# Expert-output read-back before the final combine: an added two-part load for the 64-row tail tile

A Trainium2 kernel in raw Bass, reviewed for correctness before it was run.

## The reference

~~~python
import jax, jax.numpy as jnp
from jax import lax
import numpy as np
D_MODEL = 1024
BATCH = 1
SEQ = 512
DEPTH = 1
DEC_BATCH = 8
DEC_SEQ = 8
PAST_LEN = 4096
PAGE_SIZE = 128
D_MIX = D_MODEL
D_A = D_MIX // 2
D_B = D_MIX - D_A
GROUP_DIM = 64
N_GROUPS_A = D_A // GROUP_DIM
N_GROUPS_B = D_B // GROUP_DIM
CONV_A = 3
CONV_B = 31
IN_COLS = 3 * D_A + 2 * D_B
N_EXPERT_GROUPS = 4
EXPERTS_PER_GROUP = 8
N_EXPERTS = N_EXPERT_GROUPS * EXPERTS_PER_GROUP
TOP_K_FINE = 2
D_EXPERT = D_MODEL // 4
RMS_EPS = 1e-6
LN_EPS = 1e-5
kernel_name = "hymba_conv_hier_moe_step"
def _rmsnorm(x, g):
    xf = x.astype(jnp.float32)
    y = xf * lax.rsqrt(jnp.mean(xf * xf, axis=-1, keepdims=True) + RMS_EPS)
    return (y * g.astype(jnp.float32)).astype(x.dtype)
def _layernorm(x, g, b):
    xf = x.astype(jnp.float32)
    mu = jnp.mean(xf, axis=-1, keepdims=True)
    var = jnp.mean(jnp.square(xf - mu), axis=-1, keepdims=True)
    y = (xf - mu) * lax.rsqrt(var + LN_EPS)
    return (y * g.astype(jnp.float32) + b.astype(jnp.float32)).astype(x.dtype)
def _causal_dwconv(u_pad, w):
    c = u_pad.shape[-1]
    return lax.conv_general_dilated(
        u_pad, w[:, None, :].astype(u_pad.dtype), window_strides=(1,), padding='VALID',
        dimension_numbers=('NWC', 'WIO', 'NWC'), feature_group_count=c)
def _hier_moe(h, w_coarse, b_coarse, w_fine, b_fine, w_gate, w_up, w_down):
    n, t_len, d = h.shape
    t = h.reshape(n * t_len, d)
    coarse_logits = (t @ w_coarse).astype(jnp.float32) + b_coarse.astype(jnp.float32)
    coarse_prob = jax.nn.softmax(coarse_logits, axis=-1)
    grp = jnp.argmax(coarse_logits, axis=-1)
    p_grp = jnp.take_along_axis(coarse_prob, grp[:, None], axis=-1)
    fine_logits = jnp.einsum('td,gde->tge', t, w_fine).astype(jnp.float32) + b_fine.astype(jnp.float32)
    fine_sel = jnp.take_along_axis(fine_logits, grp[:, None, None], axis=1)[:, 0]
    top_v, top_i = lax.top_k(fine_sel, TOP_K_FINE)
    p_exp = jax.nn.softmax(top_v, axis=-1) * p_grp
    expert_idx = grp[:, None] * EXPERTS_PER_GROUP + top_i
    combine = jnp.sum(jax.nn.one_hot(expert_idx, N_EXPERTS, dtype=jnp.float32) * p_exp[..., None], axis=1)
    out = jnp.zeros((n * t_len, d), jnp.float32)
    for e in range(N_EXPERTS):
        hid = jax.nn.silu(t @ w_gate[e]) * (t @ w_up[e])
        out = out + combine[:, e:e + 1] * (hid @ w_down[e]).astype(jnp.float32)
    return out.astype(h.dtype).reshape(n, t_len, d)
def _layer(x, prev_a, prev_b, g_mix, w_in, conv_a_w, conv_b_w, conv_b_bias, ln_g, ln_b, w_out,
           g_ffn, w_coarse, b_coarse, w_fine, b_fine, w_gate, w_up, w_down):
    h = _rmsnorm(x, g_mix)
    proj = h @ w_in
    b_a = proj[..., :D_A]
    c_a = proj[..., D_A:2 * D_A]
    v_a = proj[..., 2 * D_A:3 * D_A]
    v_b = proj[..., 3 * D_A:3 * D_A + D_B]
    g_b = proj[..., 3 * D_A + D_B:]
    u_pad = jnp.concatenate([prev_a.astype(x.dtype), c_a * v_a], axis=1)
    z_a = b_a * _causal_dwconv(u_pad, conv_a_w)
    new_a = u_pad[:, -(CONV_A - 1):]
    g_pad = jnp.concatenate([prev_b.astype(x.dtype), v_b * jax.nn.sigmoid(g_b)], axis=1)
    z_b = _causal_dwconv(g_pad, conv_b_w) + conv_b_bias
    z_b = jax.nn.silu(_layernorm(z_b, ln_g, ln_b))
    new_b = g_pad[:, -(CONV_B - 1):]
    x = x + jnp.concatenate([z_a, z_b], axis=-1) @ w_out
    x = x + _hier_moe(_rmsnorm(x, g_ffn), w_coarse, b_coarse, w_fine, b_fine, w_gate, w_up, w_down)
    return x, new_a, new_b
def setup_inputs(seed: int = 0) -> dict:
    key = jax.random.key(seed)
    ks = jax.random.split(key, 24)
    f32 = jnp.float32
    nrm = lambda k, shape, s: jax.random.normal(k, shape, f32) * s
    return {
        "x_prompt": nrm(ks[0], (BATCH, SEQ, D_MODEL), 1.0),
        "x_sample": nrm(ks[1], (DEC_BATCH, DEC_SEQ, D_MODEL), 1.0),
        "state_conv_a": nrm(ks[2], (DEPTH, DEC_BATCH, CONV_A - 1, D_A), 1.0),
        "state_conv_b": nrm(ks[3], (DEPTH, DEC_BATCH, CONV_B - 1, D_B), 1.0),
        "g_mix": 1.0 + nrm(ks[4], (DEPTH, D_MODEL), 0.02),
        "w_in": nrm(ks[5], (DEPTH, D_MODEL, IN_COLS), D_MODEL ** -0.5),
        "conv_a_w": nrm(ks[6], (DEPTH, CONV_A, D_A), CONV_A ** -0.5),
        "conv_b_w": nrm(ks[7], (DEPTH, CONV_B, D_B), CONV_B ** -0.5),
        "conv_b_bias": nrm(ks[8], (DEPTH, D_B), 0.02),
        "ln_g": 1.0 + nrm(ks[9], (DEPTH, D_B), 0.02),
        "ln_b": nrm(ks[10], (DEPTH, D_B), 0.02),
        "w_out": nrm(ks[11], (DEPTH, D_MIX, D_MODEL), D_MIX ** -0.5),
        "g_ffn": 1.0 + nrm(ks[12], (DEPTH, D_MODEL), 0.02),
        "w_coarse": nrm(ks[13], (DEPTH, D_MODEL, N_EXPERT_GROUPS), D_MODEL ** -0.5),
        "b_coarse": nrm(ks[14], (DEPTH, N_EXPERT_GROUPS), 0.01),
        "w_fine": nrm(ks[15], (DEPTH, N_EXPERT_GROUPS, D_MODEL, EXPERTS_PER_GROUP), D_MODEL ** -0.5),
        "b_fine": nrm(ks[16], (DEPTH, N_EXPERT_GROUPS, EXPERTS_PER_GROUP), 0.01),
        "w_gate": nrm(ks[17], (DEPTH, N_EXPERTS, D_MODEL, D_EXPERT), D_MODEL ** -0.5),
        "w_up": nrm(ks[18], (DEPTH, N_EXPERTS, D_MODEL, D_EXPERT), D_MODEL ** -0.5),
        "w_down": nrm(ks[19], (DEPTH, N_EXPERTS, D_EXPERT, D_MODEL), D_EXPERT ** -0.5),
        "g_final": 1.0 + nrm(ks[20], (D_MODEL,), 0.02),
    }
def reference(x_prompt, x_sample, state_conv_a, state_conv_b, g_mix, w_in, conv_a_w, conv_b_w,
              conv_b_bias, ln_g, ln_b, w_out, g_ffn, w_coarse, b_coarse, w_fine, b_fine,
              w_gate, w_up, w_down, g_final):
    xp, xs = x_prompt, x_sample
    na_p, nb_p, na_s, nb_s = [], [], [], []
    for l in range(DEPTH):
        params = (g_mix[l], w_in[l], conv_a_w[l], conv_b_w[l], conv_b_bias[l], ln_g[l], ln_b[l],
                  w_out[l], g_ffn[l], w_coarse[l], b_coarse[l], w_fine[l], b_fine[l],
                  w_gate[l], w_up[l], w_down[l])
        zero_a = jnp.zeros((xp.shape[0], CONV_A - 1, D_A), xp.dtype)
        zero_b = jnp.zeros((xp.shape[0], CONV_B - 1, D_B), xp.dtype)
        xp, a_p, b_p = _layer(xp, zero_a, zero_b, *params)
        xs, a_s, b_s = _layer(xs, state_conv_a[l], state_conv_b[l], *params)
        na_p.append(a_p); nb_p.append(b_p); na_s.append(a_s); nb_s.append(b_s)
    y_prompt = _rmsnorm(xp, g_final)
    y_sample = _rmsnorm(xs, g_final)
    new_conv_a_prompt = jnp.stack(na_p, axis=0)
    new_conv_b_prompt = jnp.stack(nb_p, axis=0)
    new_conv_a_sample = jnp.stack(na_s, axis=0)
    new_conv_b_sample = jnp.stack(nb_s, axis=0)
    return (y_prompt, y_sample, new_conv_a_prompt, new_conv_b_prompt, new_conv_a_sample, new_conv_b_sample)
_drawn_inputs = setup_inputs
def setup_inputs(seed=0):
    import zlib
    import numpy as np
    out = dict(_drawn_inputs(seed))
    spreads = {}
    factors = {'conv_b_bias': 3.144,
     'ln_g': 8.981,
     'ln_b': 3.759,
     'b_coarse': 11.549,
     'b_fine': 13.663,
     'g_final': 25.722,
     'g_ffn': 3.09}
    for name, (base, spread) in spreads.items():
        noise = np.random.default_rng([zlib.crc32(name.encode()), seed]).standard_normal(out[name].shape)
        drawn = base * np.exp(spread * noise) if base else spread * noise
        out[name] = __import__('jax').numpy.asarray(drawn.astype(out[name].dtype))
    for name, factor in factors.items():
        out[name] = (out[name] * factor).astype(out[name].dtype)
    return out
~~~

## The kernel before

This version passed the check below.

Parts that the change does not touch are left out, as marked.

~~~python
import concourse.bass as bass
from concourse import mybir
from contextlib import ExitStack
D = 1024
P = 128
KC = D // P
SEQ = 512
NS, SL = 8, 8
NTOK = SEQ + NS * SL
NT = (NTOK + P - 1) // P
TROWS = [min(P, NTOK - t * P) for t in range(NT)]
CUT = [slice(0, 2 * P), slice(2 * P, NTOK)]
LEN = [2 * P, NTOK - 2 * P]
DA = 512
CC = DA // P
KA, KB = 3, 31
HA, HB = KA - 1, KB - 1
UA = HA + SEQ + NS * (HA + SL)
UB = HB + SEQ + NS * (HB + SL)
SA, SB = HA + SEQ, HB + SEQ
WA, WB = HA + SL, HB + SL
NG, EG = 4, 8
NE = NG * EG
F = 256
T = 64
NSLOT = 6
WR = 2 * NG + NE
NEVER = -3.0e38
NPAIR = NE // 2
NBLK = NPAIR + NE + (2 * NTOK - NE * (T // 2 + 1)) // T
NIDX = NBLK + 4
PAD = 2048
QR = NS * HB // 2
XN_DVE = 4
BY_PE = (1, 3)
FINISH = (0, 2, 1, 4, 3)
RMS_EPS, LN_EPS = 1e-6, 1e-5
def build_step(nc, a, out):
    fp32, bf16, fp16 = mybir.dt.float32, mybir.dt.bfloat16, mybir.dt.float16
    i32, u32 = mybir.dt.int32, mybir.dt.uint32
    ALU = mybir.AluOpType
    ACT = mybir.ActivationFunctionType
    AX = mybir.AxisListType
    y_prompt, y_sample, na_p, nb_p, na_s, nb_s = out
    ctx = ExitStack()
    with ctx:
        def sb(name, shape, dt=fp32):
            return ctx.enter_context(nc.sbuf_tensor(name, shape, dt))
        def sem(name):
            return ctx.enter_context(nc.semaphore(name))
        h2_dram = nc.dram_tensor("h2_rows", (NTOK, D), fp32, kind="Internal").ap()
        y_dram = nc.dram_tensor("y_rows", (2 * NTOK, D), fp32, kind="Internal").ap()
        y_half = y_dram.rearrange("r (h d) -> (r h) d", h=2)
        PART = KC * F
        RX = sb("region_x", [P, NT * D])
        RH = sb("region_h", [P, NT * D])
        RW = sb("region_w", [P, 5 * KC * DA])
        SLOT0 = sb("slot0", [P, 3 * PART])
        ub_t = sb("ub", [P, CC * UB])
        ua_t = sb("ua", [P, CC * UA])
        z_t = sb("z", [P, KC * NTOK])
        x_in = RX[:, :].rearrange("p (t d) -> p t d", t=NT)
        hT = RH[:, 0:KC * NTOK].rearrange("p (k n) -> p k n", k=KC)
        x1 = RH[:, :].rearrange("p (t d) -> p t d", t=NT)
        SEC = KC * DA
# ... lines 66 to 78 left out
        sqj = z_t[:, 2 * D:3 * D]
        st = [RX[:, i * NTOK:(i + 1) * NTOK] for i in range(5)]
        tA = RX[:, 5 * NTOK:5 * NTOK + UA]
        tB = RX[:, 5 * NTOK + UA:5 * NTOK + 2 * UA]
        rs = RX[:, 5 * NTOK + 2 * UA:6 * NTOK + 2 * UA]
        conv_odd = rs[:, 0:SEQ]
        conv_prod = slot_dn[0][:, 0:NS * SL * KB]
        sq = ub_t[:, 0:CC * NTOK].rearrange("p (c n) -> p c n", c=CC)
        x1T = RX[:, 0:D].rearrange("p (k n) -> p k n", k=KC)
        h2 = RX[:, D:3 * D].rearrange("p (b d) -> p b d", b=2)
# ... lines 89 to 93 left out
        hidT = ua_t[:, 2 * P:3 * P]
        yg = [[(SLOT0 if k == 0 else RW)[:, t * D:(t + 1) * D] for t in range(NT)] for k in range(2)]
        ident = sb("ident", [P, P])
        lnmean = sb("lnmean", [P, P])
# ... lines 98 to 120 left out
        RTW = 900
# ... lines 122 to 131 left out
        PAIRS, ODD, LASTP, ORDER = NE + 1, NE + 2, NE + 3, NE + 4
        ENDS = ORDER + NE
        BITS = 6
# ... lines 135 to 137 left out
        NCON = 18 + 2 * CC
        NP = KB + KA + 3
# ... lines 140 to 144 left out
        ps = [ctx.enter_context(nc.psum_tensor(f"bank{i}", [P, 512], fp32)) for i in range(8)]
# ... lines 146 to 204 left out
        s_ranked = sem("s_ranked")
        s_again = sem("s_again")
        s_place, s_placed, s_placel = sem("s_place"), sem("s_placed"), sem("s_placel")
        s_ab = sem("s_ab")
        s_inv = sem("s_inv")
        s_tab = sem("s_tab")
        s_route = sem("s_route")
        s_gi = sem("s_gi")
        s_si = sem("s_si")
        s_sl = sem("s_sl")
        s_stage = sem("s_stage")
        s_gath = [sem(f"s_gath{b}") for b in range(2)]
        s_xt_ps = sem("s_xt_ps")
        s_xt = sem("s_xt")
        s_gu = sem("s_gu")
        s_silu = sem("s_silu")
        s_hid = sem("s_hid")
        s_hT_ps = sem("s_hT_ps")
        s_hidT = sem("s_hidT")
        s_down = sem("s_down")
        s_yc = sem("s_yc")
        s_ysc = [sem(f"s_ysc{b}") for b in range(2)]
        s_mv = sem("s_mv")
        s_wexp = [[sem(f"s_wexp{i}_{n}") for n in ("gate", "up", "down")] for i in range(NSLOT)]
        s_yg = [[sem(f"s_yg{k}_{t}") for t in range(NT)] for k in range(2)]
        s_sq3 = sem("s_sq3")
        s_fin1, s_fin = sem("s_fin1"), sem("s_fin")
        s_rstd3, s_diag, s_comb = sem("s_rstd3"), sem("s_diag"), sem("s_comb")
        s_sqhalf, s_eps3 = sem("s_sqhalf"), sem("s_eps3")
        s_norm = [sem(f"s_norm{t}") for t in range(NT)]
        s_out = sem("s_out")
        at = [0]
        def col(n):
            at[0] += n
            return rt[:, at[0] - n:at[0]]
        iota32, iotaq, rplace = col(NE), col(NBLK), col(P)
        iota16, groupof = col(NPAIR), col(NE)
        expert_at, pair_at = iota32, iota16
        row_f = col(2 * NT)
        halfp = col(1)
        pgr, ngm, w12 = col(NT), col(NT), col(2 * NT)
        sbase = col(NE)
        ends = col(NE)
        pick2 = col(4 * NE)
        v8 = col(8 * NT)
        e4, barred, masked, dlt = col(NG * NT), col(NE), col(NE), col(NT)
        evens = col(NE)
        low32, sgn, sgnq, lower = col(2 * NT), col(2 * NT), col(2 * NT), col(2 * NT)
        rankf, rplf = col(2 * NT), col(2 * NT)
        blkf = col(2 * NT)
        assert at[0] <= RTW
        ati = [0]
        def coli(n):
            ati[0] += n
            return rti[:, ati[0] - n:ati[0]]
        ranki, rpl, qrel = coli(2 * NT), coli(2 * NT), coli(2 * NT)
        pari, pairu = rtu[:, 0:2 * NT], rtu[:, 2 * NT:4 * NT]
        counti, nbi = coli(NE), coli(NE)
        nblki, pairi, parti, rowi = coli(1), coli(1), coli(1), coli(2 * NT)
        ohr = ua_t[:, 0:NT * P].bitcast(fp16).rearrange("p (i r) -> p i r", i=2 * NT)
        ohe = ua_t[:, NT * P:NT * P + 2 * NT * NE].rearrange("p (i e) -> p i e", e=NE)
        ohp = ua_t[:, NT * P + 2 * NT * NE:NT * P + 3 * NT * NE].rearrange("p (i m) -> p i m", m=NPAIR)
        ohq = z_t[:, 2 * PART:2 * PART + NT * NBLK].bitcast(fp16).rearrange("p (i q) -> p i q", i=2 * NT)
        vrow, vge = [z_t[:, 2 * PART + (NT + i) * NBLK:2 * PART + (NT + i + 1) * NBLK] for i in range(2)]
        def two(v, t):
            return v[:, 2 * t:2 * t + 2]
        early = ps[7][:, 64 + 6 * NE:64 + 7 * NE]
        def ranks(t):
            bank = 6 + min(t, NT - 1) % 2
            return ps[bank][:, 64 + t * NE:64 + (t + 1) * NE]
        def place_rows(engine, t):
            for i in (2 * t, 2 * t + 1):
                ins = engine.tensor_scalar(ohr[:, i, :], rplace, rplf[:, i:i + 1], row_f[:, i:i + 1],
                                           ALU.is_equal, ALU.mult)
            return ins
        lgv = lg[:, :].rearrange("p (t n) -> p t n", t=NT)
        wrv = wr[:, :].rearrange("p (k n) -> p k n", k=KC)
        def sample(ap, start, width, lo, n):
            return ap[:, start:start + NS * width].rearrange("p (s w) -> p s w", s=NS)[:, :, lo:lo + n]
        block = ctx.enter_context(nc.Block())
        @block.sync
        def _(sp):
            xp, xs = a["x_prompt"][0], a["x_sample"].rearrange("s l d -> (s l) d")
            def rows_of(t):
                return xp[t * P:(t + 1) * P, :] if t < NT - 1 else xs[:, :]
            def load_x(t):
                sp.dma_start(x_in[0:TROWS[t], t, :], rows_of(t)).then_inc(s_x[t], 16)
            cols = {"b": 0, "c": 1, "va": 2, "vb": 3, "gb": 4}
            w_in = a["w_in"][0].rearrange("(k p) n -> p k n", p=P)
            def load_vb(lo, hi, done):
                sp.dma_start(sec["vb"][:, lo:hi, :], w_in[:, lo:hi, cols["vb"] * DA:(cols["vb"] + 1) * DA]).then_inc(done, 16)
            for t in range(2):
                load_x(t)
            load_vb(0, KC // 2, s_w0)
            for t in range(2, NT - 1):
                load_x(t)
            load_vb(KC // 2, KC, s_w["vb"])
            def load_section(n):
                sp.dma_start(sec[n], w_in[:, :, cols[n] * DA:(cols[n] + 1) * DA]).then_inc(s_w[n], 16)
            load_section("gb")
            load_x(NT - 1)
            r = 0
            for name, n in (("conv_b_w", KB), ("conv_a_w", KA)):
                sp.dma_start(prow[r:r + n, :], a[name][0]).then_inc(s_par, 16)
                r += n
            for name in ("conv_b_bias", "ln_g", "ln_b"):
                sp.dma_start(prow[r:r + 1, :], a[name]).then_inc(s_par, 16)
                r += 1
            sp.dma_start(sa_rows[:, :], a["state_conv_a"][0].rearrange("s j c -> (s j) c")).then_inc(s_par, 16)
            hb = a["state_conv_b"][0].rearrange("s j c -> (s j) c")
            for i in range(2):
                sp.dma_start(sb_rows[0:QR, i * DA:(i + 1) * DA], hb[i * QR:(i + 1) * QR, :]).then_inc(s_par, 16)
            for n in ("c", "va", "b"):
                load_section(n)
            parts = (a["w_gate"][0].rearrange("e (p k) f -> p e (k f)", k=KC),
                     a["w_up"][0].rearrange("e (p k) f -> p e (k f)", k=KC),
                     a["w_down"][0].rearrange("e (p c) d -> p e (c d)", c=F // P))
            def load_part(i, part, e):
                dst = slot_dn[i] if part == 2 else slot_gu[i][:, part * PART:(part + 1) * PART]
                sp.dma_start(dst, parts[part][:, bass.ds(e, 1), :].rearrange("p e n -> p (e n)"))\
                  .then_inc(s_wexp[i][part], 16)
            def load_expert(i, e):
                for part in range(3):
                    load_part(i, part, e)
            for part in range(2):
                load_part(0, part, 0)
            sp.dma_start(wrv[:, :, 0:NG], a["w_coarse"][0].rearrange("(k p) g -> p k g", p=P)).then_inc(s_rp, 16)
            for g in range(NG):
                sp.dma_start(wrv[:, :, 2 * NG + g * EG:2 * NG + (g + 1) * EG],
                             a["w_fine"][0, g].rearrange("(k p) e -> p k e", p=P)).then_inc(s_rp, 16)
            sp.dma_start(rbias[:, 0:NG], a["b_coarse"].to_broadcast([P, NG])).then_inc(s_rp, 16)
            sp.dma_start(rbias[:, 2 * NG:WR],
                         a["b_fine"].rearrange("l g e -> l (g e)").to_broadcast([P, NE])).then_inc(s_rp, 16)
            sp.wait_ge(s_chunk, 2 * CC)
            sp.dma_start(w_out_sb, a["w_out"][0].rearrange("(k p) n -> p k n", p=P)).then_inc(s_wout, 16)
            sp.wait_ge(s_chunk, 5 * CC)
            for t in range(NT):
                sp.dma_start(x1[0:TROWS[t], t, :], rows_of(t)).then_inc(s_xr, 16)
            sp.wait_ge(s_cb, 1)
            load_part(0, 2, 0)
            load_expert(1, 1)
            load_expert(2, 2)
            sp.wait_ge(s_za, CC)
            sp.wait_ge(s_zn, 2 * CC)
            load_part(5, 1, 5)
            load_part(5, 2, 5)
            sp.wait_ge(s_o, NT)
            load_expert(3, 3)
            sp.wait_ge(s_h2, NT)
            load_part(4, 0, 4)
            load_part(4, 1, 4)
            load_part(4, 2, 4)
            for i in range(2):
                sp.wait_ge(s_h2d[i], 16 * ((NT + 1 - i) // 2))
            sp.wait_ge(s_x1t, 2 * NT)
            sp.wait_ge(s_gath[0], 16)
            load_part(5, 0, 5)
            sp.wait_ge(s_tab, 1)
            def reload(it, i):
                e = sp.value_load(bound[0:1, bass.ds(it * NSLOT + (i + ORDER), 1)], min_val=0, max_val=NE - 1)
                last = sp.value_load(bound[0:1, bass.ds(it * NSLOT + (i + 1 - NSLOT), 1)],
                                     min_val=1, max_val=NBLK)
                for part in range(3):
                    if part == 0:
                        sp.wait_ge(s_gu, last)
                    if part == 2:
                        sp.wait_ge(s_down, last)
                    load_part(i, part, e)
            with sp.Fori(1, NE // NSLOT) as it:
                for i in range(NSLOT):
                    reload(it, i)
            for i in range(NE % NSLOT):
                reload(NE // NSLOT, i)
            pairs = sp.value_load(bound[0:1, PAIRS:PAIRS + 1], min_val=NPAIR // 2, max_val=NBLK // 2)
            odd = sp.value_load(bound[0:1, ODD:ODD + 1], min_val=0, max_val=1)
            sp.wait_ge(s_ysc[1], pairs * 16)
            sp.wait_ge(s_ysc[0], (pairs + odd) * 16)
            for t, k in ((0, 0), (0, 1), (2, 0), (1, 0), (2, 1), (1, 1), (4, 0), (4, 1), (3, 0), (3, 1)):
                sp.dma_start(yg[k][t][0:TROWS[t], :], y_dram[k * NTOK + t * P:k * NTOK + t * P + TROWS[t], :])\
                  .then_inc(s_yg[k][t], 16)
            for t in FINISH:
                dst = y_prompt[0, t * P:(t + 1) * P, :] if t < NT - 1 else y_sample.rearrange("s l d -> (s l) d")
                sp.wait_ge(s_norm[t], 1)
                sp.dma_start(dst, x1[0:TROWS[t], t, :]).then_inc(s_out, 16)
            sp.wait_ge(s_hout, 16 * 5)
            sp.wait_ge(s_out, 16 * NT)
        @block.scalar
        def _(act):
            def rms(at, n, t, squared, done):
                act.wait_ge(squared, t + 1)
                nc.scalar.activation(small[0:n, at + 24 + t:at + 25 + t], small[0:n, at + t:at + t + 1], ACT.Sqrt,
                                     scale=1.0 / D, bias=eps_rms[0:n, :]).then_inc(done, 1)
            for i, name in enumerate(("g_mix", "g_ffn")):
                act.dma_start(grow[i * KC:(i + 1) * KC, :], a[name][0].rearrange("(k p) -> k p", p=P)).then_inc(s_gmix, 16)
            act.wait_ge(s_eps, 1)
            nc.scalar.activation(small[:, 62:63], eps_rms, ACT.Sqrt)
            for t in range(NT):
                act.wait_ge(s_x[t], 16)
                if t:
                    act.wait_ge(s_sq1, t)
                n = TROWS[t]
                nc.scalar.activation(sqj[0:n, :], x_in[0:n, t, :], ACT.Square,
                                     accum_out=small[0:n, t:t + 1]).then_inc(s_sq1, 1)
                rms(0, n, t, s_sq1, s_rms1)
            for t in range(XN_DVE, NT):
                n = TROWS[t]
                act.wait_ge(s_rstd1, t - XN_DVE + 1)
                act.wait_ge(s_xT, t - 1)
                nc.scalar.activation(xn[0:n, t % 2, :], x_in[0:n, t, :], ACT.Copy, scale=small[0:n, 24 + t:25 + t])\
                  .then_inc(s_xn, 1)
            def evac(i, bank, dst, func):
                act.wait_ge(s_chunk, i + 1)
                for j in range(2):
                    ins = nc.scalar.activation(dst[:, CUT[j]], ps[2 * bank + j][:, 0:LEN[j]], func)
                ins.then_inc(s_evac, 1)
            def states():
                act.wait_ge(s_const, NCON)
                act.wait_ge(s_pT, 1)
                nc.scalar.activation(par[:, :], ps[4][:, 0:CC * NP], ACT.Copy)
                for c in range(CC):
                    nc.scalar.activation(sample(ua[:, c, :], SA, WA, 0, HA),
                                         ps[4][:, 256 + c * NS * HA:256 + (c + 1) * NS * HA].rearrange("p (s j) -> p s j", s=NS),
                                         ACT.Copy)
                    ins = nc.scalar.activation(sample(ub[:, c, :], SB, WB, 0, HB),
                                               ps[6 + c // 2][:, (c % 2) * NS * HB:(c % 2 + 1) * NS * HB]
                                               .rearrange("p (s j) -> p s j", s=NS), ACT.Copy)
                ins.then_inc(s_hist, 1)
            act.wait_ge(s_xn, NT)
            for c in range(CC):
                if c:
                    act.wait_ge(s_ub, c)
                evac(2 * c, 0, st[0], ACT.Copy)
                if c == 0:
                    nc.scalar.activation(small[:, 63:64], eps_rms, ACT.Sigmoid)
                evac(2 * c + 1, 1, st[1], ACT.Sigmoid)
                if c == 0:
                    states()
            for c in range(CC):
                if c:
                    act.wait_ge(s_ua, c)
                evac(2 * CC + 3 * c, 0, st[2], ACT.Copy)
                evac(2 * CC + 3 * c + 1, 1, st[3], ACT.Copy)
                if c == 1:
                    act.wait_ge(s_hist, 3)
                    nc.scalar.activation(st_p[0:HB, :], ps[6][0:HB, :], ACT.Copy)
                    nc.scalar.activation(st_b[0:QR, 0:DA], ps[7][0:QR, :], ACT.Copy).then_inc(s_histc, 1)
                if c == 3:
                    act.wait_ge(s_var, 1)
                    for j in range(2):
                        nc.scalar.activation(rs[:, CUT[j]], ps[6 + j][:, 0:LEN[j]], ACT.Sqrt, bias=eps_ln).then_inc(s_lnsd, 1)
                if c:
                    act.wait_ge(s_za, c)
                evac(2 * CC + 3 * c + 2, 2, st[4], ACT.Copy)
                if c == 1:
                    act.wait_ge(s_hist, 4)
                    nc.scalar.activation(st_b[0:QR, DA:2 * DA], ps[6][0:QR, :], ACT.Copy).then_inc(s_histc, 1)
                if c == 2:
                    for k in range(CC):
                        act.wait_ge(s_dev, k + 1)
                        nc.scalar.activation(sq[:, k, :], z[:, CC + k, :], ACT.Square).then_inc(s_sqb, 1)
            for j in range(2):
                for k in range(CC):
                    act.wait_ge(s_zn, j * CC + k + 1)
                    nc.scalar.activation(z[:, CC + k, CUT[j]], z[:, CC + k, CUT[j]], ACT.Silu,
                                         scale=parv[:, k, KB + KA + 1:KB + KA + 2],
                                         bias=parv[:, k, KB + KA + 2:KB + KA + 3]).then_inc(s_zb, 1)
            act.wait_ge(s_var, 1)
            act.dma_start(gexp[:, :], a["g_ffn"][0].rearrange("(p k) -> p k", k=KC)).then_inc(s_gf, 16)
            for t in range(NT):
                n = TROWS[t]
                act.wait_ge(s_x1, 2 * t + 2)
                if t >= 2:
                    act.wait_ge(s_h2d[t % 2], 16 * (t // 2))
                nc.scalar.activation(h2[0:n, t % 2, :], x1[0:n, t, :], ACT.Square,
                                     accum_out=small[0:n, 8 + t:9 + t]).then_inc(s_sq2, 1)
                rms(8, n, t, s_sq2, s_rms2)
                if t:
                    act.wait_ge(s_lg, t)
                for j in range(2):
                    act.wait_ge(s_x1t, 2 * t + j + 1)
                    nc.scalar.activation(x1T[:, 4 * j:4 * j + 4, 0:n],
                                         ps[4 + j][:, 0:4 * n].rearrange("p (k n) -> p k n", k=4), ACT.Copy)\
                      .then_inc(s_x1T, 1)
                act.wait_ge(s_rstd2, t + 1)
                nc.scalar.activation(h2[0:n, t % 2, :].rearrange("r (k p) -> r k p", k=KC),
                                     x1[0:n, t, :].rearrange("r (p k) -> r k p", k=KC), ACT.Copy,
                                     scale=small[0:n, 32 + t:33 + t]).then_inc(s_h2, 1)
                act.wait_ge(s_h2, t + 1)
                act.dma_start(h2_dram[t * P:t * P + n, :], h2[0:n, t % 2, :]).then_inc(s_h2d[t % 2], 16)
                if t == 2:
                    act.wait_ge(s_histc, 4)
                    act.wait_ge(s_hist, 6)
                    act.dma_start(gfin, a["g_final"].rearrange("(l d) -> l d", l=1).to_broadcast([P, D])).then_inc(s_gfin, 16)
                    act.dma_start(nb_p[0, 0], st_p[0:HB, :]).then_inc(s_hout, 16)
                    act.dma_start(na_s[0].rearrange("s j c -> (s j) c"), st_p[32:32 + NS * HA, :]).then_inc(s_hout, 16)
                    act.dma_start(na_p[0, 0], st_p[64:64 + HA, :]).then_inc(s_hout, 16)
                    nbs = nb_s[0].rearrange("s j c -> (s j) c")
                    for i in range(2):
                        act.dma_start(nbs[i * QR:(i + 1) * QR, :], st_b[0:QR, i * DA:(i + 1) * DA]).then_inc(s_hout, 16)
            act.wait_ge(s_mask, NT)
            nc.scalar.activation(e4, e4, ACT.Exp).then_inc(s_ex, 1)
            nc.scalar.activation(dlt, dlt, ACT.Exp).then_inc(s_ex, 1)
            act.wait_ge(s_tab, 1)
            pairs = act.value_load(bound[0:1, PAIRS:PAIRS + 1], min_val=NPAIR // 2, max_val=NBLK // 2)
            odd = act.value_load(bound[0:1, ODD:ODD + 1], min_val=0, max_val=1)
            def block_of(q, b):
                act.wait_ge(s_gu, q * 2 + (b + 1))
                nc.scalar.activation(sg_m, ps[1][:, 0:P], ACT.Silu).then_inc(s_silu, 1)
                act.wait_ge(s_down, q * 2 + (b + 1))
                if not isinstance(q, int):
                    act.wait_ge(s_ysc[b], q * 16)
                nc.scalar.activation(yblk[b], ps[3][:, :], ACT.Copy).then_inc(s_yc, 1)
            for b in range(2):
                block_of(0, b)
            with act.Fori(1, pairs) as q:
                for b in range(2):
                    block_of(q, b)
            with act.If(odd > 0):
                block_of(pairs, 0)
            nc.scalar.activation(small[:, 62:63], eps_rms, ACT.Sqrt)
            for at, t in enumerate(FINISH):
                n = TROWS[t]
                if t in BY_PE:
                    i = BY_PE.index(t)
                    act.wait_ge(s_comb, i + 1)
                    nc.scalar.activation(yg[0][t][:, 512:D], ps[5 + 2 * i][:, :], ACT.Square,
                                         accum_out=small[:, 8 + t:9 + t]).then_inc(s_sqhalf, 1)
                    nc.scalar.activation(yg[0][t][:, 0:512], ps[4 + 2 * i][:, :], ACT.Square,
                                         accum_out=small[:, 16 + t:17 + t]).then_inc(s_sq3, 1)
                    act.wait_ge(s_sq3, at + 1)
                    act.wait_ge(s_eps3, i + 1)
                    nc.scalar.activation(small[:, 40 + t:41 + t], small[:, 16 + t:17 + t], ACT.Sqrt,
                                         scale=1.0 / D, bias=small[:, 48 + t:49 + t]).then_inc(s_rms3, 1)
                    continue
                act.wait_ge(s_fin, t // 2 + 1)
                nc.scalar.activation(yg[0][t][0:n, :], x1[0:n, t, :], ACT.Square,
                                     accum_out=small[0:n, 16 + t:17 + t]).then_inc(s_sq3, 1)
                act.wait_ge(s_sq3, at + 1)
                nc.scalar.activation(small[0:n, 40 + t:41 + t], small[0:n, 16 + t:17 + t], ACT.Sqrt,
                                     scale=1.0 / D, bias=eps_rms[0:n, :]).then_inc(s_rms3, 1)
        @block.gpsimd
        def _(pool):
            pool.memset(eps_rms, RMS_EPS).then_inc(s_eps, 1)
            pool.memset(ident[:, :], 0.0).then_inc(s_const0, 1)
            pool.memset(onesb[:, :], 1.0).then_inc(s_ident, 1)
            pool.wait_ge(s_const0, 1)
            pool.affine_select(out=ident[:, :], in_=ident[:, :], compare_op=ALU.not_equal, fill=1.0,
                               base=0, pattern=[[-1, P]], channel_multiplier=1).then_inc(s_ident, 1)
            pool.memset(before[:, :], 1.0).then_inc(s_const0, 1)
            pool.memset(lnmean[:, :], 1.0 / DA).then_inc(s_const, 1)
            for c in range(CC):
                pool.memset(ub[:, c, 0:HB], 0.0).then_inc(s_const, 1)
                pool.memset(ua[:, c, 0:HA], 0.0).then_inc(s_const, 1)
            pool.memset(lg[:, :], 0.0).then_inc(s_const, 1)
            pool.memset(rbias[:, NG:2 * NG], NEVER).then_inc(s_const, 1)
            pool.memset(wrv[:, :, NG:2 * NG], 0.0).then_inc(s_const, 1)
            pool.memset(carry, 0.0).then_inc(s_const, 1)
            pool.memset(bound[0:1, 0:1], 0).then_inc(s_const, 1)
            pool.memset(gidx[:, NBLK:NIDX], PAD).then_inc(s_const, 1)
            pool.memset(eps_ln, LN_EPS).then_inc(s_const, 1)
            H = T // 4
            halves = rplace.rearrange("p (k h a b) -> p k h a b", k=2, h=2, a=H)
            rows_lower, rows_upper = halves[:, :, 0, :, :], halves[:, :, 1, :, :]
            for v, pat, base, mul in ((iota32, [[1, NE]], 0, 0), (iotaq, [[1, NBLK]], 1, 0),
# ... lines 569 to 571 left out
                                      (parti, [[1, 1]], 0, 1),
                                      (rowi, [[-P, NT], [-NTOK, 2]], PAD, -1)):
                pool.iota(v, pattern=pat, base=base, channel_multiplier=mul,
                          allow_small_or_imprecise_dtypes=True).then_inc(s_const, 1)
# ... lines 576 to 579 left out
            for c in range(CC):
# ... lines 581 to 584 left out
                pool.tensor_tensor(sample(ub[:, c, :], SB, WB, HB, SL),
                                   sv[:, SEQ:NTOK].rearrange("p (s l) -> p s l", s=NS),
                                   sg[:, SEQ:NTOK].rearrange("p (s l) -> p s l", s=NS), ALU.mult).then_inc(s_ub, 1)
                pool.wait_ge(s_ub, c + 1)
                pool.tensor_copy(hist_b[:, c, :].rearrange("p (s j) -> p s j", s=NS),
# ... lines 590 to 593 left out
            for c in range(CC):
                pool.wait_ge(s_evac, 2 * CC + 3 * c + 2)
                pool.tensor_tensor(ua[:, c, HA:HA + SEQ], st[2][:, 0:SEQ], st[3][:, 0:SEQ], ALU.mult)
                pool.tensor_tensor(sample(ua[:, c, :], SA, WA, HA, SL),
                                   st[2][:, SEQ:NTOK].rearrange("p (s l) -> p s l", s=NS),
                                   st[3][:, SEQ:NTOK].rearrange("p (s l) -> p s l", s=NS), ALU.mult).then_inc(s_ua, 1)
                pool.wait_ge(s_ua, c + 1)
                pool.tensor_copy(hist_a[:, c, :].rearrange("p (s j) -> p s j", s=NS),
# ... lines 602 to 615 left out
                pool.tensor_tensor(z[:, c, 0:SEQ], tA[:, 0:SEQ], st[4][:, 0:SEQ], ALU.mult)
                pool.tensor_tensor(z[:, c, SEQ:NTOK].rearrange("p (s l) -> p s l", s=NS),
                                   tA[:, SA:SA + NS * WA].rearrange("p (s w) -> p s w", s=NS)[:, :, 0:SL],
                                   st[4][:, SEQ:NTOK].rearrange("p (s l) -> p s l", s=NS), ALU.mult).then_inc(s_za, 1)
            for t in range(NT - 1):
                pool.wait_ge(s_place, t + 1)
# ... lines 622 to 628 left out
            def fetch(b, rows):
                pool.indirect_dma_start(stage[b], None, h2_dram[:, :],
                                        bass.IndirectOffsetOnAxis(ap=rows, axis=0),
                                        bounds_check=NTOK - 1, oob_is_err=False).then_inc(s_gath[b], 16)
            for b in range(2):
                fetch(b, gidx[:, b:b + 1])
            pairs = pool.value_load(bound[0:1, PAIRS:PAIRS + 1], min_val=NPAIR // 2, max_val=NBLK // 2)
            odd = pool.value_load(bound[0:1, ODD:ODD + 1], min_val=0, max_val=1)
            def gather(g, b):
                pool.tensor_copy(gcol[:, b:b + 1], gidx[:, bass.ds(g, 1)]).then_inc(s_gi, 1)
                pool.wait_ge(s_gi, g - 1)
                pool.tensor_tensor(carry[:, 0:1], carry[:, 1:2], carry[:, 1:2], ALU.add)
                fetch(b, gcol[:, b:b + 1])
            def scatter(g, b, count):
                pool.wait_ge(s_yc, count)
                pool.tensor_copy(scol[:, b:b + 1], sidx[:, bass.ds(g, 1)]).then_inc(s_si, 1)
                pool.wait_ge(s_si, count)
                pool.tensor_tensor(carry[:, 2:3], carry[:, 1:2], carry[:, 1:2], ALU.add)
# ... lines 647 to 651 left out
            def scatter_rows(b, rows):
                pool.indirect_dma_start(y_half, bass.IndirectOffsetOnAxis(ap=rows, axis=0),
                                        yblk[b], None,
                                        bounds_check=4 * NTOK - 1, oob_is_err=False).then_inc(s_ysc[b], 16)
            pool.wait_ge(s_yc, 1)
            pool.memset(scol[:, :], 0).then_inc(s_si, 1)
            for k in range(3):
                pool.tensor_copy(slast[:, k:k + 1], sidx[:, bass.ds(pairs * 2 + (k - 2), 1)]).then_inc(s_sl, 1)
            pool.wait_ge(s_sl, 3)
            for g in range(2, 4):
# ... lines 662 to 677 left out
        def _(dve):
# ... lines 679 to 728 left out
            for c in range(CC):
                dve.wait_ge(s_ub, c + 1)
                zc = z[:, CC + c, 0:SEQ]
                zs = z[:, CC + c, SEQ:NTOK]
                bias = parv[:, c, KB + KA:KB + KA + 1]
                acc = (zc, conv_odd)
                even = conv(nc.vector.tensor_scalar(zc, ub[:, c, 0:SEQ], wB(c, 0), bias, ALU.mult, ALU.add))
                windows = bass.AP(ub_t, c * UB + SB, ((CC * UB, P), (WB, NS), (1, SL), (1, KB)))
                taps = parv[:, c, 0:KB].unsqueeze(1).unsqueeze(1).to_broadcast([P, NS, SL, KB])
                prod = conv(nc.vector.tensor_tensor(conv_prod.rearrange("p (s l j) -> p s l j", s=NS, l=SL),
# ... lines 739 to 916 left out
            dve.wait_ge(s_inv, 1)
            nc.vector.tensor_scalar(vge[0:T, :], ps[0][0:T, 0:NBLK], float(PAD - NTOK), -float(NTOK), ALU.is_le, ALU.mult)
            link(nc.vector.tensor_scalar(vrow, ps[0][:, 0:NBLK], -1.0, float(PAD), ALU.mult, ALU.add))
            nc.vector.tensor_tensor(gidx[:, 0:NBLK], vrow[0:T, :], vge[0:T, :], ALU.add).then_inc(s_tab, 1)
# ... lines 921 to 960 left out
            def add_row(t, k):
                n = TROWS[t]
                dve.wait_ge(s_yg[k][t], 16)
                if k:
                    dve.wait_ge(s_fin1, t // 2 + 1)
                nc.vector.scalar_tensor_tensor(out=x1[0:n, t, :], in0=yg[k][t][0:n, :],
                                               scalar=w12[0:n, k * NT + t:k * NT + t + 1],
                                               in1=x1[0:n, t, :], op0=ALU.mult, op1=ALU.add)\
# ... lines 969 to 994 left out
            for t in (1, 4, 3):
                normed(t)
        @block.tensor
        def _(pe):
            mm = nc.tensor.matmul
            tr = nc.tensor.transpose
            pe.wait_ge(s_ident, 2)
            def keep_busy(n, bank=5):
# ... lines 1003 to 1059 left out
            pe.wait_ge(s_hT, NT)
            part("vb", 0, SEQ, NTOK, range(KC)).then_inc(s_chunk, 1)
            part("gb", 1, SEQ, NTOK, range(KC)).then_inc(s_chunk, 1)
            params()
            for c in range(1, CC):
# ... lines 1065 to 1157 left out
            for t in range(NT):
# ... lines 1159 to 1167 left out
                else:
                    for k in range(KC):
# ... lines 1170 to 1173 left out
                        for j in range(2):
                            ins = mm(ps[2 * (t % 2) + j][j * T:j * T + TROWS[t], :], z[:, k, t * P:NTOK],
                                     w_out_sb[:, k, j * 512:(j + 1) * 512], start=(k == 0), stop=(k == KC - 1))
                    ins.then_inc(s_o, 1)
# ... lines 1178 to 1200 left out
            H = T // 2
# ... lines 1202 to 1240 left out
            def pair(it, i, first=None):
                if first is None:
                    first = pe.value_load(bound[0:1, bass.ds(it * NSLOT + i, 1)], min_val=0, max_val=NBLK - 1)
                both = pe.value_load(bound[0:1, bass.ds(it * (NSLOT // 2) + (i // 2 + ENDS), 1)],
                                     min_val=(1 << BITS) + 1, max_val=(NBLK << BITS) + NBLK)
                after = pe.snap(both >> BITS)
# ... lines 1247 to 1270 left out
            for i, t in enumerate(BY_PE):
                for k in range(2):
                    pe.wait_ge(s_yg[k][t], 16)
                    for j in range(2):
                        ins = mm(ps[4 + 2 * i + j][:, :], diag[i][k], yg[k][t][:, j * 512:(j + 1) * 512],
                                 start=False, stop=(k == 1))
                ins.then_inc(s_comb, 1)
_INS = ["x_prompt", "x_sample", "state_conv_a", "state_conv_b", "g_mix", "w_in", "conv_a_w", "conv_b_w",
        "conv_b_bias", "ln_g", "ln_b", "w_out", "g_ffn", "w_coarse", "b_coarse", "w_fine", "b_fine",
        "w_gate", "w_up", "w_down", "g_final"]
_OUTS = [(1, SEQ, D), (NS, SL, D), (1, 1, HA, DA), (1, 1, HB, DA), (1, NS, HA, DA), (1, NS, HB, DA)]
def kernel(**inputs):
# ... lines 1283 to 1288 left out
    for name in _INS:
        v = _np.ascontiguousarray(inputs[name])
        arrays[f"in_{name}"] = v
        args[name] = nc.dram_tensor(f"in_{name}", v.shape, _mybir.dt.from_np(v.dtype), kind="ExternalInput").ap()
    for i, shape in enumerate(_OUTS):
        outs.append(nc.dram_tensor(f"out_{i}", shape, _mybir.dt.float32, kind="ExternalOutput").ap())
# ... lines 1295 to 1298 left out
~~~

## The change

The last token tile (t = 4) has only 64 rows, so its buffer `yg[0][4]` uses half of the 128 partitions. The change adds one DMA that fills all 128 partitions. Partitions 0..63 get the tail tile's first-expert rows and partitions 64..127 get its second-expert rows, through a three-level source pattern over `y_dram`. The DMA reports on the tile's existing semaphore, and the rest of the finish is unchanged.

~~~diff
--- before.py
+++ after.py
@@ -381,8 +381,10 @@
             sp.wait_ge(s_ysc[0], (pairs + odd) * 16)
             for t, k in ((0, 0), (0, 1), (2, 0), (1, 0), (2, 1), (1, 1), (4, 0), (4, 1), (3, 0), (3, 1)):
                 sp.dma_start(yg[k][t][0:TROWS[t], :], y_dram[k * NTOK + t * P:k * NTOK + t * P + TROWS[t], :])\
                   .then_inc(s_yg[k][t], 16)
+            sp.dma_start(yg[0][4][:, :],
+                         bass.AP(y_dram.tensor, 512 * D, ((NTOK * D, 2), (D, 64), (1, D)))).then_inc(s_yg[0][4], 16)
             for t in FINISH:
                 dst = y_prompt[0, t * P:(t + 1) * P, :] if t < NT - 1 else y_sample.rearrange("s l d -> (s l) d")
                 sp.wait_ge(s_norm[t], 1)
                 sp.dma_start(dst, x1[0:TROWS[t], t, :]).then_inc(s_out, 16)
~~~

## The check

The check is the build for the chip, then a run in the instruction-level simulator with its race detector on. The run must end, and the outputs must be finite and agree with the reference within bounds. The ways it can end:

A. it passes
B. a data race: two accesses to the same memory (SBUF, PSUM or DRAM) that nothing orders, a PSUM bank conflict among them
C. a semaphore race: a wait that different increments can meet, or an increment or clear that is not ordered with a wait and can change what the wait sees
D. deadlock or hang: instructions wait on each other for ever, whether the build finds the cycle, the simulator stops, or the run times out
E. NaN or inf turns up in an output or on the way
F. wrong values: finite, but they differ from the reference by more than the check allows
G. a read of memory that was never written or still holds another tile's data, or an access out of bounds
H. the build refuses the kernel: no space, an operand or instruction that the hardware rules do not allow, or a check of the builder such as low-precision accumulation
I. the chip stops the program with an error

## The review, before the run

**Source range.** The offset `512 * D` is row 512. The pattern `((NTOK * D, 2), (D, 64), (1, D))` reads rows 512..575 and then rows 576 + 512 = 1088 to 1151. `y_dram` has 2·576 = 1152 rows, so the read is in bounds. Both groups are the rows that the loop already loads for (4,0) and (4,1).

**Order behind the scatters.** The new DMA is issued after `sp.wait_ge(s_ysc[1], pairs * 16)` and the matching wait on `s_ysc[0]`. The read of `y_dram` is therefore ordered as well as the ten existing loads are.

**Destination range.** `yg[0][4]` is `SLOT0[:, 4096:5120]`, and SLOT0 has 3·2048 = 6144 columns, so it fits. Partitions 64..127 of those columns are old expert weights. Their reuse rests on the same `s_ysc` waits as tiles 0 to 3, which already overwrite all 128 partitions. No line shown reads those upper partitions afterwards.

**Write against write.** The loop already contains (4,0), which writes `yg[0][4][0:64, :]`. The new DMA writes `yg[0][4][:, :]`, so partitions 0..63 × 1024 floats are written twice. Between the two, SP issues only (4,1), (3,0) and (3,1), and it waits on nothing. The Trainium skill's page "DMA: Bandwidth & Descriptors" says that two DMAs on one queue start in order but their writes are not ordered, and that only the completion semaphore orders them. SP never waits on `s_yg[0][4]`.

**Read against write.** Tile 4 is not in `BY_PE = (1, 3)`, so the DVE combines it in `add_row`. It does `dve.wait_ge(s_yg[k][t], 16)` and then reads `yg[k][t][0:n, :]` with n = 64. The count now runs to 32, but the wait still asks for 16. The first load alone supplies 16, so the DVE may read while the second load writes the same bytes.

**A second writer.** ACT later uses the same buffer as scratch: `nc.scalar.activation(yg[0][t][0:n, :], x1[0:n, t, :], ACT.Square, ...)`. It is gated by `s_fin`, which descends from the same wait of 16. Nothing orders this write with the new DMA either.

**Semaphore.** `s_yg[0][4]` had one producer and one threshold. It now has two concurrent producers of 16 each and a wait at 16. Either increment, or a mixture of partial increments from both, can satisfy the wait. No line shown waits for 32, and SP's closing waits cover only `s_hout` and `s_out`. This is a semaphore race as well. The overlapping buffer write comes before the second increment, so the memory conflict is the likelier first report.

**Values.** Both loads put identical bytes into partitions 0..63. A late rewrite could disturb only ACT's Square output, which is discarded because `accum_out` carries the result. Wrong numbers are therefore unlikely. NaN is unlikely too, since the same `y_dram` rows are already loaded for (4,0) and (4,1).

**Shapes.** The destination is [128, 1024] and the source is [2, 64, 1024], with equal element counts. The other DMAs shown use `rearrange` or `to_broadcast` so that the two shapes match. A strict equality check in the builder would refuse this line. The SBUF side steps partitions only in dim 0, which the hardware rules allow.

**Hang.** No wait was added and every old threshold is still reached, so no cycle appears. PSUM is not touched.

**Least trusted place.** The pair formed by the (4,0) load and the new `sp.dma_start(yg[0][4][:, :], ...)`: overlapping destinations, no wait between them, and a reader that waits for one completion only.

Chances: A 7%, B 56%, C 19%, D 1%, E 1%, F 1%, G 1%, H 13%, I 1%.

Forecast: B

## The result

The version failed with a data race.

~~~text
RaceCondition: Single-core race (core 0)
WRITE(slot0) without proper synchronization with prior op WRITE(slot0) that updates s_yg0_4 to 16, but this WRITE only waited on s_yg0_4 >= 0. Both are SDMA packets (numbered per (queue, engine) ring, over the whole run, in the order their producers registered them): prior is packets on HWDGE queue of SP (qSPDynamicHW) engines 0,1,2,3,4,5,6,7,8,9,10,11,12,13,14,15 (#134 on engine 0); current is packets on HWDGE queue of SP (qSPDynamicHW) engines 0,1 (#138 on engine 0): the two DMAs spray these bytes over their engines differently (or the simulator does not know which engine moves which byte of [cut]
Prior Instruction I-441 :  SP DMACopy out=[dt.float32@slot0_set+4096:[[6144, 64], [1, 1024]]] in=[dt.float32@y_rows_set+524288:[[1024, 64], [1, 1024]]] queue=qSPDynamicHW mode=Copy oob_is_err=True cce_op=AluOpType.bypass single_packet=False ant_dge_precooked=False  update:S[s_yg0_4]+=16
Current Instruction I-445 :  SP DMACopy out=[dt.float32@slot0_set+4096:[[6144, 128], [1, 1], [1, 1024]]] in=[dt.float32@y_rows_set+524288:[[589824, 2], [1024, 64], [1, 1024]]] queue=qSPDynamicHW mode=Copy oob_is_err=True cce_op=AluOpType.bypass single_packet=False ant_dge_precooked=False  update:S[s_yg0_4]+=16
~~~

## Why

The fault is a pair of DMAs on the SP queue that write the same bytes with no wait between them. The loop over `(t, k)` contains (4, 0), which issues `sp.dma_start(yg[k][t][0:TROWS[t], :], ...)` with `TROWS[4]` = 576 − 512 = 64. The added statement after the loop then writes `yg[0][4][:, :]`, that is, all 128 partitions of the same 1024 columns. Partitions 0..63 belong to both.

The tool's two instructions match this. I-441 writes `slot0_set+4096:[[6144, 64], [1, 1024]]` from `y_rows_set+524288`, and 524288 = 512 · 1024 is the source offset of (4, 0). I-445 starts at the same two addresses with 128 partitions. After (4, 0) the loop issues (4, 1), (3, 0) and (3, 1), three DMAs. The added one comes next, so 441 + 4 = 445.

The message says that the second write "only waited on s_yg0_4 >= 0". SP performs no wait between the two. Sharing a queue does not replace one, because data descriptors may finish their writes out of order and only a completed semaphore count orders them.

The message also says that the two DMAs spray the bytes differently. I-441 has 64 as the outermost size on both sides and uses engines 0 to 15. I-445 has 2 outermost at the source and 128 at the destination. The largest count up to 16 that divides both is 2, and the tool lists engines 0 and 1. Bytes that engines 2 to 15 moved in I-441 are rewritten by other engines in I-445, so ring order cannot help either.

Both DMAs also add 16 to `s_yg[0][4]`, so the total becomes 32, while `add_row` still does `dve.wait_ge(s_yg[k][t], 16)`. The wait therefore no longer means that either load has landed. The printed message reports only the write against the write. Whether the checker would also object to the DVE's read, to ACT's Square written over `yg[0][4]`, or to the shared semaphore is not settled.

No repair is shown. Deleting the added statement gives back the earlier version, which passed the check. If the two-part layout is wanted, the smallest change is to take (4, 0) out of the loop's list (not run). The new DMA is then the only load into that buffer and the only source of 16 on `s_yg[0][4]`, and the existing threshold means that all its data has landed; ACT's later Square comes behind that wait through `s_fin`. It would still run on two engines.

Two partial changes do not cure it (not run):
- `sp.wait_ge(s_yg[0][4], 16)` before the new DMA orders the two writes. It leaves the DVE's wait already met while the second write is in flight.
- Raising only the DVE's wait to 32 orders the reader. It leaves the two writes unordered.

The rows that the source pattern reads have no part in the fault, though its outermost 2 sets the engine count. It ends at row 1151 of 1152 rows, and both SP waits on `s_ysc` come before it. The instruction printed in the message shows that the builder accepted its shape.

## On a chip

It could do harm on a chip, although the overlapping writes themselves carry identical bytes. The Trainium skill's page "DMA: Bandwidth & Descriptors" says that a hardware-generated DMA on k engines has 16 − k added to its semaphore at once; with k = 2 that is 14, so two completions from the first load could bring `s_yg[0][4]` to 16 and let the DVE combine rows that have not landed. This rests on that page and on the engine counts in the message; it was not run on a chip.

## The review in hindsight

The forecast was right. The deciding step was "Write against write": it listed the three DMAs between the two writers and noted that SP "waits on nothing". The semaphore paragraph then ranked the memory conflict ahead of the semaphore race.

The weak step is in the values paragraph: "A late rewrite could disturb only ACT's Square output" and "Wrong numbers are therefore unlikely." It assumed that the first load had landed whenever the DVE's wait passed. Yet the semaphore paragraph had just allowed "a mixture of partial increments from both". Working out the engine count would have shown the size of the hole. Source outermost 2 against destination 128 gives two engines, so 14 of the 16 can arrive with no data. The DVE could then read old slot contents, which is more than a harmless rewrite.

The 13% on a build refusal rested on how other DMAs are written rather than on a rule; the message shows the builder took the pattern.

## What to carry to other kernels

When a DMA is added that refills a buffer, look for an earlier load of the same bytes that is still in the list, and ask which wait separates the two. One issuing engine and one queue do not order their writes, and identical data does not satisfy the race detector. When the addition reuses an existing semaphore, recount the producers against every threshold: with two DMAs in flight on one semaphore, a wait for 16 does not show that either has landed, and the gap is widest when a small outermost dimension confines one of them to a few engines.
